# A change to a kernel

A Trainium2 kernel in raw Bass. Each change is traced through the code before it is run; then its result is given, and at the end why.

## The inputs

From the reference program:

~~~python
D_MODEL = 1024
BATCH = 1
SEQ = 2048
DEPTH = 1
CTX_LEN = 256
GRID_W = 64
W_LRU = D_MODEL // 2
W_POOL = D_MODEL // 4
W_CONF = D_MODEL // 4
W_MIX = W_LRU + W_POOL + W_CONF
LRU_HEADS = 8
LRU_HD = W_LRU // LRU_HEADS
LRU_CONV = 4
LRU_C = 8.0
POOL_WINDOWS = (2, 4, 8, 16)
POOL_GROUPS = len(POOL_WINDOWS)
POOL_GD = W_POOL // POOL_GROUPS
CONF_K = 31
IN_WIDTHS = (W_LRU, W_LRU, W_POOL, W_POOL, W_CONF, W_CONF, W_CONF)
N_IN = sum(IN_WIDTHS)
IN_SPLITS = tuple(int(v) for v in np.cumsum(IN_WIDTHS)[:-1])
EPS = 1e-6
LN_EPS = 1e-5
kernel_name = "hybrid_lru_pool_conformer_dit"
~~~

The reference program's inputs, by name, type and shape:

~~~text
x: float32 [1, 2048, 1024]
c: float32 [1, 1024]
ctx: float32 [1, 256, 1024]
c_ctx: float32 [1024]
w_mod: float32 [1, 1024, 3072]
b_mod: float32 [1, 3072]
g_pre: float32 [1, 1024]
w_in: float32 [1, 1024, 2304]
lru_conv_w: float32 [1, 4, 512]
lru_conv_b: float32 [1, 512]
lru_wa: float32 [1, 2, 8, 64, 64]
lru_ba: float32 [1, 2, 512]
lru_wx: float32 [1, 2, 8, 64, 64]
lru_bx: float32 [1, 2, 512]
lru_lambda: float32 [1, 2, 512]
pool_w: float32 [1, 4, 64, 64]
pool_scale: float32 [1, 256]
conf_dw: float32 [1, 31, 256]
conf_dw_b: float32 [1, 256]
conf_ln_g: float32 [1, 256]
conf_ln_b: float32 [1, 256]
conf_pw: float32 [1, 256, 256]
w_out: float32 [1, 1024, 1024]
g_post: float32 [1, 1024]
~~~

## The kernel

This version passes the check below. Parts that the changes do not touch are left out, as marked.

~~~python
import concourse.bass as bass
from concourse import mybir
from contextlib import ExitStack
P = 128
D = 1024
SEQ = 2048
CTX = 256
KD = D // P
CH = 512
NCH = SEQ // CH
TPC = CH // P
NT_IN = 18
V_LRU, G_LRU, V_POOL, G_POOL, V_CONF, GG_CONF, G_CONF = 0, 4, 8, 10, 12, 14, 16
N_LRU = 4
CONF_K = 31
HALO = CONF_K // 2
PH = 8
EPS = 1e-6
LN_EPS = 1e-5
PAR = {}
_n = 0
for _name, _w in (("c", 16), ("b_mod", 16), ("g_pre", 8), ("lru_ba", 8), ("lru_bx", 8), ("lam", 8),
# ... lines 23 to 26 left out
N_PAR = _n
ORDER = [0, 1, 12, 14, 13, 15, 2, 3, 8, 9, 4, 5, 6, 7, 10, 11, 16, 17]
UNITS = [(o, c) for c in range(NCH) for o in (0, 1)] + [(o, c) for o in range(2, NT_IN) for c in range(NCH)]
N_CU = N_LRU
def unit_of(tile, chunk):
    return N_CU + UNITS.index((ORDER.index(tile), chunk))
STEPS = N_LRU * (NCH + 1)
PIECES = ["ctx", 1, 0, NCH - 1, 2]
LAST_PIECE = [0, 3, 4, 4, 4]
LAST_USE = [0, 3, NCH, NCH, 3]
CONF_FIRST = 3
GATES_AFTER = [8 + 2 * min(q, CONF_FIRST) + 3 * max(q - CONF_FIRST, 0) for q in range(STEPS)]
CONF_JOBS = [(i, c) for i in (0, 1) for c in range(NCH)]
TAPS_IN_STEP = [13, 14, 17, 14, 13]
def tap_plan():
    taps = [(j, k) for j in range(len(CONF_JOBS)) for k in range(CONF_K)]
    plan = [[] for _ in range(STEPS)]
    for q in range(CONF_FIRST, STEPS):
        n = TAPS_IN_STEP[q % (NCH + 1)] if q + 1 < STEPS else len(taps)
        plan[q], taps = taps[:n], taps[n:]
    first = [min(q for q in range(STEPS) if (j, 0) in plan[q]) for j in range(len(CONF_JOBS))]
    last = [max(q for q in range(STEPS) if (j, CONF_K - 1) in plan[q]) for j in range(len(CONF_JOBS))]
    return plan, first, last
TAPS_BEHIND = 5
SIDE_BEHIND = ("mu", "pmm", "pw", "pool")
TAP_PLAN, JOB_FIRST, JOB_LAST = tap_plan()
JOB_LOAD = [CONF_FIRST - 1, CONF_FIRST] + [JOB_LAST[j - 2] + 1 for j in range(2, len(CONF_JOBS))]
assert all(l < f for l, f in zip(JOB_LOAD, JOB_FIRST))
def splits_before(q):
    t, s = divmod(q, NCH + 1)
    return (2 * NCH + 1) * t + (2 * s - 1 if s else 0)
def mixer_kernel(nc, x, ctx, par, w_mod, b_gate, g_post, w_in, gate_w, pool_w, conf_pw, w_out,
# ... lines 59 to 61 left out
    ACT = mybir.ActivationFunctionType
    ALU = mybir.AluOpType
    es = ExitStack()
    with es:
        base = (nc.sbuf_base + 31) // 32 * 32
        end = nc.sbuf_usable_end
        def at(name, shape, off, dt=f32):
            return nc.alloc_sbuf_tensor_at(name, shape, dt, offset=off)
        class Area:
            def __init__(self, off, limit):
                self.off, self.limit = off, limit
            def take(self, name, shape, dt=f32):
                t = at(name, shape, self.off, dt)
                n = 4
                for v in shape[1:]:
                    n *= v
                self.off += (n + 31) // 32 * 32
                assert self.off <= self.limit, (name, self.off, self.limit)
                return t
# ... lines 81 to 87 left out
        wraw = fixed.take("wraw", [P, KD, P])
# ... lines 89 to 108 left out
        sph = a3.take("sph", [P, 2, CH], f32r)
        spl = a3.take("spl", [P, 2, CH], f32r)
# ... lines 111 to 132 left out
        py = a4.take("py", [P, CH])
# ... lines 134 to 160 left out
        def col(i, n=1):
            return sml[:, i:i + n]
# ... lines 163 to 172 left out
        def par_col(name, i=0, n=1):
            return prm[:, PAR[name] + i:PAR[name] + i + n]
        bank = [es.enter_context(nc.psum_tensor(f"bank{i}", [P, CH], f32)) for i in range(8)]
# ... lines 176 to 183 left out
        def sem(name):
            return es.enter_context(nc.semaphore(name))
# ... lines 186 to 195 left out
        s_wr, s_whi, s_wlo = sem("w_raw_in"), sem("w_hi"), sem("w_lo")
# ... lines 197 to 200 left out
        s_sh, s_sl, s_pg, s_sig = sem("split_hi"), sem("split_lo"), sem("gates_done"), sem("sigmoids")
# ... lines 202 to 224 left out
        GROUPS = [("ctx", CTX // P)] + [(c, TPC) for c in range(NCH)]
        def tiles_before(g):
            return 0 if g == 0 else CTX // P + TPC * (g - 1)
        def group_cols(g):
            return (c3, c3 + CTX) if g == 0 else ((g - 1) * CH, g * CH)
        def rows(g, i, k0, k1):
            if g == 0:
                return cbuf[:, i, k0:k1, :]
            a = (g - 1) * CH + i * P
            return xg[:, k0:k1, a:a + P]
        def low_place(g, k):
            return hcl[:, k, :] if g == 0 else xTl[:, k, (g - 1) * CH:g * CH]
        def slices(ap):
            return ap.rearrange("p (k j) -> p k j", j=P)
        def early_w(t):
            if t < 2:
                return wh[:, t], wl[:, t]
            a = c3 + CTX + (t - 2) * P
            return xTh[:, :, a:a + P], ewl[:, t - 2]
        W_JOBS = [(t, early_w(t)) for t in range(4)] + [(ORDER[o], (wh[:, o % 2], wl[:, o % 2])) for o in range(2, NT_IN)]
        def w_slot_free(w):
            if w < 4:
                return 0
            o = w - 2 - 2
            return N_CU + max(n for n, (oo, c) in enumerate(UNITS) if oo == o) + 1
        def w_job_of(o):
            return o if o < 2 else o + 2
        def step_chunks(s):
            return (None, None) if s == 0 else (s - 1, NCH - s)
        def xc_piece(c):
            return xc[:, 0:CTX] if c is None or c == "ctx" else xc[:, CTX + c * CH:CTX + (c + 1) * CH]
        LN_JOBS = list(range(NCH))
        POOL_JOBS = [(i, c) for c in range(NCH) for i in (0, 1)]
        rest = [("unit", n) for n in range(GATES_AFTER[-1] + 1, len(UNITS))]
        TAIL, rest = rest[:-2], rest[-2:]
        side = [("wo", k) for k in range(KD)]
        side[3:3], side[6:6] = [("gmm", 0)], [("gmm", 1)]
        side += [("item", k) for k in range(KD)]
        for c in range(NCH + 1):
            now, before = c < NCH, c > 0
            steps = [("mu", c) if now else None, ("swish", c - 1) if before else None,
                     ("pmm", 2 * c - 1) if before else None, ("pool", 2 * c) if now else None,
                     rest.pop(0) if rest and now else None, ("var", c) if now else None, ("pw", c - 1) if before else None,
                     ("pool", 2 * c + 1) if now else None, ("pmm", 2 * c) if now else None,
                     rest.pop(0) if rest and now else None]
            if c == 1:
                TAIL.append(("gate", 0))
            for token in [token for token in steps if token]:
                TAIL.append(token)
                if c and side and token[0] in SIDE_BEHIND:
                    TAIL.append(side.pop(0))
        TAIL += side
        assert not rest
        ITEMS = [(c, k) for c in range(NCH) for k in range(KD)]
        TILES = [(c, i) for c in range(NCH) for i in range(TPC)]
        STAGE5 = []
        for n, (c, i) in enumerate(TILES):
            STAGE5.append(("tile", n))
            if c + 1 < NCH:
                STAGE5 += [("item", (c + 1) * KD + m) for m in range(3 * i, min(3 * i + 3, KD))]
        @block.sync
        def _(sp):
            sp.dma_start(prm[:], par).then_inc(s_par, 16)
            def load_rows(g):
                src = ctx if g == 0 else x[(g - 1) * CH:g * CH, :]
                for i in range(GROUPS[g][1]):
                    sp.dma_start(rows(g, i, 0, KD), src[i * P:(i + 1) * P, :].rearrange("p (k j) -> p k j", j=P)).then_inc(s_xin[g], 16)
            def load_pos(g):
                if g >= 2:
                    sp.wait_ge(s_pad, TPC * (g - 1))
                sp.dma_start(posr[:], pos_row[g - 1]).then_inc(s_pr, 16)
            def load_w(w):
                if w >= 1:
                    sp.wait_ge(s_wlo, w)
                sp.dma_start(wraw[:], w_in[W_JOBS[w][0]]).then_inc(s_wr, 16)
            def store_out(n):
                sp.wait_ge(s_of, n + 1)
                sp.dma_start(out[n * P:(n + 1) * P, :], tout[:, n % 2, :]).then_inc(s_out[n % 2], 16)
# ... lines 303 to 321 left out
            def store_u(U):
                sp.wait_ge(s_ev, U + 1)
                if U < N_CU:
                    dst, n = uc_dram[U], CTX
                else:
                    o, c = UNITS[U - N_CU]
                    dst, n = u_dram[ORDER[o], :, c * CH:(c + 1) * CH], CH
                sp.dma_start(dst, ustage[:, U % 2, 0:n]).then_inc(s_us[U % 2], 16)
# ... lines 330 to 339 left out
            def load_item(n):
                c, k = ITEMS[n]
                if n >= 3:
                    sp.wait_ge(s_zl, n - 2)
                if c == 0 and k == 4:
                    sp.wait_ge(s_pys, 32)
                if c == 0 and k == 6:
                    sp.wait_ge(s_lys, 32)
                sp.dma_start(yb[:, n % 3, :], y_dram[k, :, c * CH:(c + 1) * CH]).then_inc(s_yg[n % 3], 16)
                gt = (G_LRU + k) if k < 4 else (G_POOL + k - 4) if k < 6 else (G_CONF + k - 6)
                sp.dma_start(gb[:, n % 3, :], u_dram[gt, :, c * CH:(c + 1) * CH]).then_inc(s_yg[n % 3], 16)
            def load_wo(k):
                if k >= 2:
                    sp.wait_ge(s_wol, k - 1)
                sp.dma_start(wor[:, k % 2, :], w_out[k * P:(k + 1) * P, :]).then_inc(s_wor[k % 2], 16)
            for kind, n in TAIL:
                if kind == "gate":
                    sp.wait_ge(s_pu, N_CU + len(UNITS))
                    sp.wait_ge(s_wlo, len(W_JOBS))
                    sp.wait_ge(s_ys, 64 * N_LRU)
                    for b in range(2):
                        sp.wait_ge(s_us[b], 16 * (N_CU + len(UNITS)) // 2)
                    load_wo(0)
                    load_wo(1)
# ... lines 364 to 400 left out
            for b in range(2):
                sp.wait_ge(s_out[b], 16 * len(TILES) // 2)
        @block.gpsimd
        def _(pool):
            g = nc.gpsimd
            def round_hi(dst, src):
                return g.tensor_scalar(dst, src, 1.0, 1.0, ALU.mult, ALU.mult)
            g.memset(ident[:], 0.0).then_inc(s_id, 1)
# ... lines 409 to 411 left out
            def add_rows(gi):
                pool.wait_ge(s_xin[gi], 16 * TPC)
                pool.wait_ge(s_pr, 16 * gi)
                for i in range(TPC):
                    r = rows(gi, i, 0, KD // 2)
                    g.tensor_tensor(out=r, in0=r, in1=slices(posr[:, i, :]), op=ALU.add).then_inc(s_pad, 1)
            def hi_group(gi, ks=range(KD)):
                a, b = group_cols(gi)
                for k in ks:
                    idx = 8 * gi + k
                    pool.wait_ge(s_f, idx + 1)
                    if gi == NCH and k == 0:
                        pool.wait_ge(s_pu, N_CU)
                    round_hi(xTh[:, k, a:b], fbuf[:, idx % 4, 0:b - a]).then_inc(s_hh, 1)
            first, second = range(0, KD // 2), range(KD // 2, KD)
            add_rows(1)
# ... lines 428 to 440 left out
            def load_gate_w(t):
                if t:
                    pool.wait_ge(s_gwl, 2 * t)
                g.dma_start(gwr[:], gate_w[t]).then_inc(s_gw, 16)
            def load_v(p):
                t, j = divmod(p, NCH + 1)
                if p >= 2:
                    pool.wait_ge(s_cv, p - 1)
                c = PIECES[j]
                if c == "ctx":
                    pool.wait_ge(s_us[t % 2], 16 * (t // 2 + 1))
                    g.dma_start(vbuf[:, p % 2, 2:2 + CTX], uc_dram[t]).then_inc(s_v[p % 2], 16)
                else:
                    a, b = max(c * CH - 2, 0), min((c + 1) * CH + 1, SEQ)
                    U = unit_of(V_LRU + t, NCH - 1)
                    for back in (0, 1):
                        pool.wait_ge(s_us[(U - back) % 2], 16 * ((U - back) // 2 + 1))
                    off = a - (c * CH - 2)
                    g.dma_start(vbuf[:, p % 2, off:off + b - a], u_dram[V_LRU + t, :, a:b]).then_inc(s_v[p % 2], 16)
            def gate_w_hi(t):
                pool.wait_ge(s_gw, 16 * (t + 1))
                if t:
                    pool.wait_ge(s_pg, (NCH + 1) * t)
                else:
                    pool.wait_ge(s_gz, 2)
                for i, h in enumerate((slice(0, 64), slice(64, 128))):
                    round_hi(gwh[h, :, h], gwr[h]).then_inc(s_gwh, 1)
                    pool.wait_ge(s_gwh, 2 * t + i + 1)
            def split_hi(q):
                t, s = divmod(q, NCH + 1)
                pool.wait_ge(s_cv, (NCH + 1) * t + LAST_PIECE[s] + 1)
                if q:
                    pool.wait_ge(s_pg, q)
                f, b = step_chunks(s)
                if s == 0:
                    round_hi(sph[:, 0, 0:CTX], xc_piece(None)).then_inc(s_sh, 1)
                else:
                    round_hi(sph[:, 0, :], xc_piece(f)).then_inc(s_sh, 1)
                    round_hi(sph[:, 1, :], xc_piece(b)).then_inc(s_sh, 1)
            def gated_input(q):
                s = q % (NCH + 1)
                f, b = step_chunks(s)
                n = CTX if s == 0 else CH
                for d, c in enumerate((f, b)):
                    pool.wait_ge(s_sig, 4 * q + d + 3)
                    I = Ib[:, d, 0:n]
                    g.tensor_tensor(out=I, in0=I, in1=xc_piece(c), op=ALU.mult).then_inc(s_ix, 1)
            def add_y(q):
                t, s = divmod(q, NCH + 1)
                if s < 3:
                    return
                for d, c in enumerate(step_chunks(s)):
                    pool.wait_ge(s_st, 2 * q + d + 1)
                    yc = yrow[:, c * CH:(c + 1) * CH]
                    g.tensor_tensor(out=yc, in0=yc, in1=Qb[:, d, :], op=ALU.add).then_inc(s_ya, 1)
                pool.wait_ge(s_ya, 4 * t + 2 * (s - 3) + 2)
                for c in step_chunks(s):
                    g.dma_start(y_dram[t, :, c * CH:(c + 1) * CH], yrow[:, c * CH:(c + 1) * CH]).then_inc(s_ys, 16)
            def load_conf(j):
# ... lines 500 to 503 left out
                for tile in (V_CONF + i, GG_CONF + i):
                    U = unit_of(tile, min(c + 1, NCH - 1))
                    for back in (0, 1):
                        pool.wait_ge(s_us[(U - back) % 2], 16 * ((U - back) // 2 + 1))
                a, b = max(c * CH - HALO, 0), min((c + 1) * CH + HALO, SEQ)
                off = a - (c * CH - HALO)
                g.dma_start(cz[:, off:off + b - a], u_dram[V_CONF + i, :, a:b]).then_inc(s_cl[j % 2], 16)
                g.dma_start(cg[:, off:off + b - a], u_dram[GG_CONF + i, :, a:b]).then_inc(s_cl[j % 2], 16)
            def store_conf(j):
                i, c = CONF_JOBS[j]
                pool.wait_ge(s_ct, j + 1)
                g.dma_start(cv_dram[i, :, c * CH:(c + 1) * CH], cgb[:, j % 2, 0:CH]).then_inc(s_cst[j % 2], 16)
            load_gate_w(0)
            load_v(0)
            load_v(1)
            gate_w_hi(0)
            split_hi(0)
            load_v(2)
            load_v(3)
            for q in range(STEPS):
                t, s = divmod(q, NCH + 1)
                more = t + 1 < N_LRU
                here, after = (NCH + 1) * t, (NCH + 1) * (t + 1)
                if s == NCH and more:
                    gate_w_hi(t + 1)
                if s == 1:
                    load_v(here + 4)
                if q + 1 < STEPS:
                    split_hi(q + 1)
                if s == 2 and more:
                    load_gate_w(t + 1)
                    load_v(after)
                    load_v(after + 1)
                if s == NCH and more:
                    load_v(after + 2)
                gated_input(q)
                add_y(q)
                if s == NCH and more:
                    load_v(after + 3)
                for j in range(len(CONF_JOBS)):
                    if JOB_LOAD[j] == q:
                        load_conf(j)
                for j in range(len(CONF_JOBS)):
                    if JOB_LAST[j] == q:
                        store_conf(j)
            pool.wait_ge(s_ys, 64 * N_LRU)
            for b in range(2):
                pool.wait_ge(s_cst[b], 16 * len(CONF_JOBS) // 2)
            g.memset(pwr[:], 0.0).then_inc(s_twz, 1)
            g.memset(onesk[:], 1.0 / 256.0).then_inc(s_twz, 1)
# ... lines 554 to 557 left out
            pool.wait_ge(s_tw, 48)
            round_hi(pwh[:], pwr[:]).then_inc(s_twh, 1)
            round_hi(cwh[:], cwr[:]).then_inc(s_twh, 1)
            W2 = CH + 2 * PH
            def load_pool(n):
                i, c = POOL_JOBS[n]
                if n:
                    pool.wait_ge(s_pd, n)
                U = unit_of(V_POOL + i, NCH - 1)
                for back in (0, 1):
                    pool.wait_ge(s_us[(U - back) % 2], 16 * ((U - back) // 2 + 1))
                a, b = max(c * CH - PH, 0), min((c + 1) * CH + PH, SEQ)
                off = a - (c * CH - PH)
                if c == 0:
                    g.memset(pv[:, 0:PH], 0.0).then_inc(s_pool, 1)
                if c == NCH - 1:
                    g.memset(pv[:, PH + CH:], 0.0).then_inc(s_pool, 1)
                g.dma_start(pv[:, off:off + b - a], u_dram[V_POOL + i, :, a:b]).then_inc(s_pvi, 16)
            def load_ln(n):
                if n:
                    pool.wait_ge(s_zc, 2 * n)
                g.dma_start(la[:], cv_dram[:, :, n * CH:(n + 1) * CH].rearrange("i p n -> p i n")).then_inc(s_la, 16)
            def zero_waits(n):
                return sum((c == 0) + (c == NCH - 1) for i, c in POOL_JOBS[:n + 1])
            def pool_sums(n):
                pool.wait_ge(s_pool, zero_waits(n))
                pool.wait_ge(s_pvi, 16 * (n + 1))
                h = slice(64, 128)
                g.tensor_tensor(out=pa[:, 0:W2 - 1], in0=pv[:, 0:W2 - 1], in1=pv[:, 1:W2], op=ALU.add).then_inc(s_pa, 1)
                pool.wait_ge(s_pa, n // 2 + 1)
                g.tensor_tensor(out=pb[h, 0:W2 - 3], in0=pa[h, 0:W2 - 3], in1=pa[h, 2:W2 - 1], op=ALU.add).then_inc(s_psm, 1)
                pool.wait_ge(s_psm, n // 2 + 1)
            def pool_hi(n):
                pool.wait_ge(s_pd, n + 1)
                if n:
                    pool.wait_ge(s_pmm, n)
                round_hi(pdh[:], py[:]).then_inc(s_pdh, 1)
            def ln_hi(n):
                for m in range(2):
                    pool.wait_ge(s_lsi, 2 * n + m + 1)
                    if n and m == 0:
                        pool.wait_ge(s_lpw, 2 * n)
                    round_hi(lsh[:, m, :], lr[:, n % 2, m, :]).then_inc(s_lhi, 1)
            def z_hi(n):
                c, k = ITEMS[n]
                pool.wait_ge(s_z, n + 1)
                if c >= 2 and k == 0:
                    pool.wait_ge(s_om, TPC * (c - 1))
                round_hi(zh[:, c % 2, k, :], yb[:, n % 3, :]).then_inc(s_zh, 1)
            load_ln(0)
            load_pool(0)
            for kind, n in TAIL:
                if kind == "mu":
                    pool_sums(2 * n)
                    if n + 1 < NCH:
                        load_ln(n + 1)
                if kind == "pool":
                    pool_hi(n)
                    if n + 1 < len(POOL_JOBS):
                        load_pool(n + 1)
                if kind == "swish":
                    ln_hi(n)
# ... lines 620 to 633 left out
        def _(act):
# ... lines 635 to 640 left out
            def w_hi(w):
                act.wait_ge(s_wr, 16 * (w + 1))
                if w_slot_free(w):
                    act.wait_ge(s_pu, w_slot_free(w))
                if w in (2, 3):
                    act.wait_ge(s_mod, 8)
                a.activation(W_JOBS[w][1][0], wraw[:], ACT.Copy).then_inc(s_whi, 1)
            def squares(gi):
                for i in range(GROUPS[gi][1]):
                    T = tiles_before(gi) + i
                    if gi == 0:
                        if i == 0:
                            act.wait_ge(s_xin[0], 16 * (CTX // P))
                    else:
                        act.wait_ge(s_pad, TPC * (gi - 1) + i + 1)
# ... lines 656 to 664 left out
            def root(gi):
                act.wait_ge(s_ssum, gi + 1)
                n = GROUPS[gi][1]
                a.activation(rst[:, 0:n], ssq[:, 0:n], ACT.Sqrt, bias=epsc, scale=1.0 / D).then_inc(s_sd, 1)
            def modulate(gi, ks=range(KD)):
                n = GROUPS[gi][1] * P
                so = mo + (16 if gi == 0 else 0)
                for k in ks:
                    idx = 8 * gi + k
                    act.wait_ge(s_tp, idx + 1)
                    if idx >= 4:
                        act.wait_ge(s_hh, idx - 3)
                        act.wait_ge(s_hl, idx - 3)
                    a.activation(fbuf[:, idx % 4, 0:n], tp[idx % 4][:, 0:n], ACT.Identity,
                                 scale=col(so + k), bias=col(so + 8 + k)).then_inc(s_f, 1)
            def evac(U):
                act.wait_ge(s_pu, U + 1)
                if U >= 2:
                    act.wait_ge(s_us[U % 2], 16 * (U // 2))
                n = CTX if U < N_CU else CH
                a.activation(ustage[:, U % 2, 0:n], pu[U % 2][:, 0:n], ACT.Copy).then_inc(s_ev, 1)
            def sigmoids(q):
                t, s = divmod(q, NCH + 1)
                n = CTX if s == 0 else CH
                act.wait_ge(s_pg, q + 1)
                for d in range(2):
                    r = gr[q % 2][d][:, 0:n]
                    a.activation(r, r, ACT.Sigmoid, bias=par_col("lru_ba", 4 * d + t)).then_inc(s_sig, 1)
                for d in range(2):
                    if q:
                        act.wait_ge(s_st, 2 * (q - 1) + d + 1)
                    a.activation(Ib[:, d, 0:n], gi_[d][:, 0:n], ACT.Sigmoid,
                                 bias=par_col("lru_bx", 4 * d + t)).then_inc(s_sig, 1)
            def decays(q):
                t, s = divmod(q, NCH + 1)
                n = CTX if s == 0 else CH
                for d in range(2):
                    kc = 4 * d + t
                    act.wait_ge(s_sig, 4 * q + d + 1)
                    if s == 0 and t or s == 4:
                        act.wait_ge(s_ya, 4 * t if s == 0 else 4 * t + 2)
                    r = gr[q % 2][d][:, 0:n]
                    a.activation(Ab[:, d, 0:n], r, ACT.Exp, scale=kn[:, kc:kc + 1]).then_inc(s_aq, 1)
                    a.activation(Qb[:, d, 0:n], r, ACT.Exp, scale=k2[:, kc:kc + 1]).then_inc(s_aq, 1)
                    a.activation(r, r, ACT.Tanh, scale=kp[:, kc:kc + 1]).then_inc(s_exp, 1)
            def roots(q):
                s = q % (NCH + 1)
                n = CTX if s == 0 else CH
                for d in range(2):
                    act.wait_ge(s_m2, 2 * q + d + 1)
                    r = gr[q % 2][d][:, 0:n]
                    a.activation(r, r, ACT.Sqrt).then_inc(s_rt, 1)
            def conf_sigmoid(j):
                i, c = CONF_JOBS[j]
                lo = HALO if c == 0 else 0
                hi = CH + HALO if c == NCH - 1 else CH + 2 * HALO
                act.wait_ge(s_cl[j % 2], 32 * (j // 2 + 1))
                cg = cgb[:, j % 2, :]
                a.activation(cg[:, lo:hi], cg[:, lo:hi], ACT.Sigmoid).then_inc(s_cgs, 1)
# ... lines 724 to 754 left out
            def unit_side(n):
                if n % 4 == 0 and n // 4 + 3 < len(W_JOBS):
                    w_hi(n // 4 + 3)
                evac(N_CU + n)
# ... lines 759 to 777 left out
            def pool_evac(m):
                i, c = POOL_JOBS[m]
                act.wait_ge(s_pmm, m + 1)
                if m:
                    act.wait_ge(s_pys, 16 * m)
                a.activation(pyo[:], pmb[m % 2][:], ACT.Copy, scale=par_col("pool_scale", i)).then_inc(s_pye, 1)
            def ln_squares(m):
                for i in range(2):
                    act.wait_ge(s_zc, 2 * m + i + 1)
                    if m and i == 0:
                        act.wait_ge(s_var, m)
                    a.activation(lq[:, i, :], lr[:, m % 2, i, :], ACT.Square).then_inc(s_lsq, 1)
            def ln_root(m):
                act.wait_ge(s_var, m + 1)
                if m:
                    act.wait_ge(s_lzn, 2 * m)
                a.activation(lsd[:], lvar[:], ACT.Sqrt, bias=lnepsc).then_inc(s_lsd, 1)
            def ln_swish(m):
                for i in range(2):
                    act.wait_ge(s_lzn, 2 * m + i + 1)
                    z = lr[:, m % 2, i, :]
                    a.activation(z, z, ACT.Silu, scale=par_col("ln_g", i),
                                 bias=par_col("ln_b", i)).then_inc(s_lsi, 1)
            def conf_evac(m):
                for i in range(2):
                    act.wait_ge(s_lpw, 2 * m + i + 1)
                    if m and i == 0:
                        act.wait_ge(s_lys, 32 * m)
                    a.activation(ly[:, i, :], lpo[i][:], ACT.Copy).then_inc(s_lye, 1)
            def out_weights_hi(k):
                act.wait_ge(s_wor[k % 2], 16 * (k // 2 + 1))
                if k == 0:
                    act.wait_ge(s_pu, N_CU + len(UNITS))
                a.activation(woh[:, k, :], wor[:, k % 2, :], ACT.Copy).then_inc(s_woh, 1)
            def gate_silu(m):
                act.wait_ge(s_yg[m % 3], 32 * (m // 3 + 1))
                a.activation(gb[:, m % 3, :], gb[:, m % 3, :], ACT.Silu).then_inc(s_sg, 1)
# ... lines 815 to 847 left out
        def _(dve):
            v = nc.vector
            chain = [0]
            def link(ins):
                chain[0] += 1
                ins.then_inc(s_dve, 1)
                dve.wait_ge(s_dve, chain[0])
            def stt(out, in0, sc, in1, op0, op1):
                return v.scalar_tensor_tensor(out=out, in0=in0, scalar=sc, in1=in1, op0=op0, op1=op1)
# ... lines 857 to 872 left out
            link(v.tensor_scalar(k2, sr, -16.0, None, ALU.mult))
            v.tensor_scalar(kn, sr, -8.0, None, ALU.mult).then_inc(s_kl, 1)
            def w_lo(w):
                dve.wait_ge(s_whi, w + 1)
                h, l = W_JOBS[w][1]
                v.tensor_tensor(out=l, in0=wraw[:], in1=h.bitcast(f32), op=ALU.subtract).then_inc(s_wlo, 1)
            def add_cols(gi):
                dve.wait_ge(s_xin[gi], 16 * TPC)
                dve.wait_ge(s_posc, 16)
                for i in range(TPC):
                    r = rows(gi, i, KD // 2, KD)
                    v.tensor_tensor(out=r, in0=r, in1=slices(posc[:]), op=ALU.add).then_inc(s_pcd, 1)
            def normalise(gi):
                n = GROUPS[gi][1]
                dve.wait_ge(s_sq, tiles_before(gi) + n)
                v.tensor_tensor(out=ssq[:, 0:n], in0=sq2[:, 0:2 * n:2], in1=sq2[:, 1:2 * n:2], op=ALU.add).then_inc(s_ssum, 1)
                dve.wait_ge(s_sd, gi + 1)
                link(v.reciprocal(rst[:, 4:4 + n], rst[:, 0:n]))
                for i in range(n):
                    r = rows(gi, i, 0, KD)
                    ins = v.tensor_scalar(r, r, rst[:, 4 + i:5 + i], None, ALU.mult)
                ins.then_inc(s_xh, 1)
            def lo_group(gi, ks=range(KD)):
                a, b = group_cols(gi)
                for k in ks:
                    idx = 8 * gi + k
                    dve.wait_ge(s_hh, idx + 1)
                    v.tensor_tensor(out=low_place(gi, k), in0=fbuf[:, idx % 4, 0:b - a],
                                    in1=xTh[:, k, a:b].bitcast(f32), op=ALU.subtract).then_inc(s_hl, 1)
            def mod_rows(blocks):
                for m in blocks:
                    dve.wait_ge(s_mod, 2 * m + 2)
                    v.tensor_copy(mrow[:, m * CH:(m + 1) * CH], bank[4 + m][0:2, :]).then_inc(s_mrow, 1)
            def scales():
                dve.wait_ge(s_modT, 4)
                m = bank[0][:, 0:32].rearrange("p (m s) -> p s m", s=2)
                for s, off in ((0, mo), (1, mo + 16)):
                    link(stt(col(off, 8), m[:, s, 8:16], 1.0, par_col("b_mod", 8, 8), ALU.add, ALU.add))
                    link(v.tensor_tensor(out=col(off, 8), in0=col(off, 8), in1=par_col("g_pre", 0, 8), op=ALU.mult))
                    link(v.tensor_tensor(out=col(off + 8, 8), in0=m[:, s, 0:8], in1=par_col("b_mod", 0, 8), op=ALU.add))
                v.memset(carry, 0.0).then_inc(s_sc, 1)
            first, second = range(0, KD // 2), range(KD // 2, KD)
            w_lo(0)
            normalise(0)
            w_lo(1)
            mod_rows((0, 1))
            add_cols(1)
# ... lines 920 to 922 left out
            lo_group(0)
            w_lo(2)
            lo_group(1, first)
            add_cols(2)
            lo_group(1, second)
            w_lo(3)
            normalise(2)
            add_cols(3)
            for gi in range(2, NCH + 1):
                lo_group(gi, first)
                if gi < NCH:
                    normalise(gi + 1)
                if gi + 2 <= NCH:
                    add_cols(gi + 2)
                lo_group(gi, second)
            w_lo(4)
            def gate_w_lo(t):
                for i, h in enumerate((slice(0, 64), slice(64, 128))):
                    dve.wait_ge(s_gwh, 2 * t + i + 1)
                    v.tensor_tensor(out=gwl[h, :, h], in0=gwr[h], in1=gwh[h, :, h].bitcast(f32),
                                    op=ALU.subtract).then_inc(s_gwl, 1)
            def conv(p):
                t, j = divmod(p, NCH + 1)
                c = PIECES[j]
                n = CTX if c == "ctx" else CH
                dst = xc_piece(c)
                vb = vbuf[:, p % 2, :]
                if c in ("ctx", 0):
                    link(v.memset(vb[:, 0:2], 0.0))
                if c in ("ctx", NCH - 1):
                    link(v.memset(vb[:, 2 + n:3 + n], 0.0))
                dve.wait_ge(s_v[p % 2], 16 * (p // 2 + 1))
                if t:
                    dve.wait_ge(s_ix, 2 * ((NCH + 1) * (t - 1) + LAST_USE[j] + 1))
                w = [par_col("conv_w", 4 * t + i) for i in range(4)]
                link(v.tensor_scalar(dst, vb[:, 0:n], w[0], par_col("conv_b", t), ALU.mult, ALU.add))
                link(stt(dst, vb[:, 1:1 + n], w[1], dst, ALU.mult, ALU.add))
                link(stt(dst, vb[:, 2:2 + n], w[2], dst, ALU.mult, ALU.add))
                stt(dst, vb[:, 3:3 + n], w[3], dst, ALU.mult, ALU.add).then_inc(s_cv, 1)
                dve.wait_ge(s_cv, p + 1)
            def split_lo(q):
                s = q % (NCH + 1)
                f, b = step_chunks(s)
                for d, c in enumerate((f,) if s == 0 else (f, b)):
                    n = CTX if s == 0 else CH
                    dve.wait_ge(s_sh, splits_before(q) + d + 1)
                    v.tensor_tensor(out=spl[:, d, 0:n], in0=xc_piece(c), in1=sph[:, d, 0:n].bitcast(f32),
                                    op=ALU.subtract).then_inc(s_sl, 1)
            def one_minus_a2(q):
                n = CTX if q % (NCH + 1) == 0 else CH
                for d in range(2):
                    dve.wait_ge(s_exp, 2 * q + d + 1)
                    r = gr[q % 2][d][:, 0:n]
                    stt(r, Qb[:, d, 0:n], 1.0, r, ALU.add, ALU.mult).then_inc(s_m2, 1)
            def scans(q):
                t, s = divmod(q, NCH + 1)
                n = CTX if s == 0 else CH
                for d, c in enumerate(step_chunks(s)):
                    dve.wait_ge(s_rt, 2 * q + d + 1)
                    dve.wait_ge(s_ix, 2 * q + d + 1)
                    I = Ib[:, d, 0:n]
                    link(v.tensor_tensor(out=I, in0=I, in1=gr[q % 2][d][:, 0:n], op=ALU.mult))
                    if s in (1, 2):
                        if t:
                            dve.wait_ge(s_ys, 64 * t)
                        o = yrow[:, c * CH:(c + 1) * CH]
                    else:
                        o = Qb[:, d, 0:n]
                    A, B, O = Ab[:, d, 0:n], I, o
                    if d:
                        A, B, O = A[:, ::-1], B[:, ::-1], o[:, ::-1]
                    ins = v.tensor_tensor_scan(out=O, data0=A, data1=B, initial=0.0 if s == 0 else carry[:, d:d + 1],
                                               op0=ALU.mult, op1=ALU.add)
                    if s == NCH:
                        ins.then_inc(s_st, 1)
                    else:
                        link(ins)
                        last = o[:, 0:1] if d else o[:, n - 1:n]
                        v.tensor_copy(carry[:, d:d + 1], last).then_inc(s_st, 1)
                        dve.wait_ge(s_st, 2 * q + d + 1)
            def glu(j):
                i, c = CONF_JOBS[j]
                lo = HALO if c == 0 else 0
                hi = CH + HALO if c == NCH - 1 else CH + 2 * HALO
                dve.wait_ge(s_cgs, j + 1)
                cz, cg = czb[:, j % 2, :], cgb[:, j % 2, :]
                link(v.tensor_tensor(out=cz[:, lo:hi], in0=cz[:, lo:hi], in1=cg[:, lo:hi], op=ALU.mult))
                if c == 0:
                    link(v.memset(cz[:, 0:HALO], 0.0))
                if c == NCH - 1:
                    link(v.memset(cz[:, CH + HALO:], 0.0))
            def tap(j, k):
                if k == 0:
                    glu(j)
                i, c = CONF_JOBS[j]
                cz, acc = czb[:, j % 2, :], cgb[:, j % 2, 0:CH]
                w = par_col("conf_dw", CONF_K * i + k)
                if k == 0:
                    link(v.tensor_scalar(acc, cz[:, 0:CH], w, par_col("conf_dw_b", i), ALU.mult, ALU.add))
                elif k < CONF_K - 1:
                    link(stt(acc, cz[:, k:k + CH], w, acc, ALU.mult, ALU.add))
                else:
                    stt(acc, cz[:, k:k + CH], w, acc, ALU.mult, ALU.add).then_inc(s_ct, 1)
            conv(0)
            gate_w_lo(0)
            split_lo(0)
            conv(1)
            done_w = 5
            for q in range(STEPS):
                t, s = divmod(q, NCH + 1)
                here, after = (NCH + 1) * t, (NCH + 1) * (t + 1)
                if s == NCH and t + 1 < N_LRU:
                    gate_w_lo(t + 1)
                if s == 0:
                    conv(here + 2)
                    conv(here + 3)
                if s == 1:
                    conv(here + 4)
                if q + 1 < STEPS:
                    split_lo(q + 1)
                behind = min(TAPS_BEHIND, len(TAP_PLAN[q]))
                ahead = len(TAP_PLAN[q]) - behind
                for j, k in TAP_PLAN[q][:ahead]:
                    tap(j, k)
                one_minus_a2(q)
                for j, k in TAP_PLAN[q][ahead:]:
                    tap(j, k)
                scans(q)
                upto = GATES_AFTER[q + 1] if q + 1 < STEPS else GATES_AFTER[-1] + 1
                while done_w < len(W_JOBS) and 4 * (done_w - 3) < upto:
                    w_lo(done_w)
                    done_w += 1
                if s == NCH - 1 and t + 1 < N_LRU:
                    conv(after)
                if s == NCH and t + 1 < N_LRU:
                    conv(after + 1)
            dve.wait_ge(s_twh, 2)
            v.tensor_tensor(out=pwl[:], in0=pwr[:], in1=pwh[:].bitcast(f32), op=ALU.subtract).then_inc(s_twl, 1)
            v.tensor_tensor(out=cwl[:], in0=cwr[:], in1=cwh[:].bitcast(f32), op=ALU.subtract).then_inc(s_twl, 1)
            def pool_diff(n):
                i, c = POOL_JOBS[n]
# ... lines 1064 to 1077 left out
                for h, w, src in ((slice(0, 64), w_lo_, pa), (slice(64, 128), w_hi_, pb)):
# ... lines 1079 to 1082 left out
                    if c == NCH - 1:
                        link(v.tensor_tensor(out=src[h, o + CH - 8:o + CH], in0=src[h, o + CH - 8:o + CH],
                                             in1=prm[h, PAR["pool_edge"] + 16 * i + 8:PAR["pool_edge"] + 16 * i + 16], op=ALU.mult))
                    ins = stt(py[h, :], src[h, o:o + CH], 1.0 / w, pv[h, PH:PH + CH], ALU.mult, ALU.subtract)
                ins.then_inc(s_pd, 1)
                dve.wait_ge(s_pdh, n + 1)
                v.tensor_tensor(out=pdl[:], in0=py[:], in1=pdh[:].bitcast(f32), op=ALU.subtract).then_inc(s_pdl, 1)
            def ln_centre(n):
                dve.wait_ge(s_mu, n + 1)
                for i in range(2):
                    v.tensor_tensor(out=lr[:, n % 2, i, :], in0=la[:, i, :], in1=lmu[:], op=ALU.subtract).then_inc(s_zc, 1)
            def ln_norm(n):
                dve.wait_ge(s_lsd, n + 1)
                link(v.reciprocal(lsd[:], lsd[:]))
                for i in range(2):
                    z = lr[:, n % 2, i, :]
                    v.tensor_tensor(out=z, in0=z, in1=lsd[:], op=ALU.mult).then_inc(s_lzn, 1)
            def ln_lo(n):
                for i in range(2):
                    dve.wait_ge(s_lhi, 2 * n + i + 1)
                    v.tensor_tensor(out=lsl[:, i, :], in0=lr[:, n % 2, i, :], in1=lsh[:, i, :].bitcast(f32),
                                    op=ALU.subtract).then_inc(s_llo, 1)
            def out_weights_lo(k):
                dve.wait_ge(s_woh, k + 1)
                v.tensor_tensor(out=wol[:, k, :], in0=wor[:, k % 2, :], in1=woh[:, k, :].bitcast(f32),
                                op=ALU.subtract).then_inc(s_wol, 1)
            def z_item(n):
                c, k = ITEMS[n]
                dve.wait_ge(s_sg, n + 1)
                z = yb[:, n % 3, :]
                v.tensor_tensor(out=z, in0=z, in1=gb[:, n % 3, :], op=ALU.mult).then_inc(s_z, 1)
                if n == 0:
                    dve.wait_ge(s_gmm, 2)
                dve.wait_ge(s_zh, n + 1)
                v.tensor_tensor(out=zl[:, c % 2, k, :], in0=z, in1=zh[:, c % 2, k, :].bitcast(f32),
                                op=ALU.subtract).then_inc(s_zl, 1)
            for kind, n in TAIL:
                if kind == "pool":
                    pool_diff(n)
                if kind == "mu":
                    ln_centre(n)
                if kind == "var":
                    ln_norm(n)
                if kind == "swish":
                    ln_lo(n)
                if kind == "unit" and n % 4 == 0 and done_w < len(W_JOBS):
                    w_lo(done_w)
                    done_w += 1
                if kind == "gate":
                    for b in range(2):
                        dve.wait_ge(s_us[b], 16 * (N_CU + len(UNITS)) // 2)
                    v.tensor_copy(crep[:], cs[:, 0:16:2].unsqueeze(2).to_broadcast([P, KD, P])).then_inc(s_cr, 1)
                if kind == "wo":
                    out_weights_lo(n)
                if kind == "item":
                    z_item(n)
            dve.wait_ge(s_gpo, 32)
# ... lines 1140 to 1163 left out
        def _(pe):
            mm = nc.tensor.matmul
            def mm3(out, wh_, wl_, xh_, xl_, first, last):
                mm(out, wh_, xh_, start=first, stop=False)
                mm(out, wh_, xl_, start=False, stop=False)
                return mm(out, wl_, xh_, start=False, stop=last)
# ... lines 1170 to 1183 left out
            def transposes(gi, ks=range(KD)):
                pe.wait_ge(s_xh, gi + 1)
                if gi == 0:
                    pe.wait_ge(s_id, 2)
                for k in ks:
                    idx = 8 * gi + k
                    if idx >= 4:
                        pe.wait_ge(s_f, idx - 3)
                    for i in range(GROUPS[gi][1]):
                        ins = nc.tensor.transpose(tp[idx % 4][:, i * P:(i + 1) * P],
                                                  rows(gi, i, k, k + 1)[:, 0, :], ident[:])
                    ins.then_inc(s_tp, 1)
            def project(U, h, l, xh, xl, n):
                if U >= 2:
                    pe.wait_ge(s_ev, U - 1)
                for k in range(KD):
                    ins = mm3(pu[U % 2][:, 0:n], h[:, k, :], l[:, k, :], xh[:, k], xl[:, k], k == 0, k == KD - 1)
                ins.then_inc(s_pu, 1)
            def unit(n):
                o, c = UNITS[n]
                w = w_job_of(o)
                pe.wait_ge(s_wlo, w + 1)
                pe.wait_ge(s_hl, 8 * (c + 2))
                cols = slice(c * CH, (c + 1) * CH)
                project(N_CU + n, wh[:, o % 2], wl[:, o % 2], xTh[:, :, cols], xTl[:, :, cols], CH)
            def gates(q):
                t, s = divmod(q, NCH + 1)
                n = CTX if s == 0 else CH
                if s == 0:
                    pe.wait_ge(s_gwl, 2 * t + 2)
                pe.wait_ge(s_sl, splits_before(q + 1))
                if q:
                    pe.wait_ge(s_sig, 4 * q)
# ... lines 1217 to 1228 left out
            for U in range(N_CU):
                pe.wait_ge(s_wlo, U + 1)
                h, l = early_w(U)
                project(U, h, l, xTh[:, :, c3:c3 + CTX], hcl[:], CTX)
# ... lines 1233 to 1248 left out
            for kind, n in TAIL:
                if kind == "unit":
                    unit(n)
                if kind == "mu":
# ... lines 1253 to 1256 left out
                    else:
                        pe.wait_ge(s_st, 2 * STEPS)
                    for i in range(2):
                        ins = mm(lmu[:], onesk[:], la[:, i, :], start=(i == 0), stop=(i == 1))
# ... lines 1261 to 1285 left out
                if kind == "gmm":
                    pe.wait_ge(s_cr, 1)
                    pe.wait_ge(s_wg, 64)
                    pe.wait_ge(s_ev, N_CU + len(UNITS))
                    for k in range(KD):
                        ins = mm(gob[n][:], crep[:, k, :], wg[:, k, n * CH:(n + 1) * CH], start=(k == 0), stop=(k == KD - 1))
                    ins.then_inc(s_gmm, 1)
            pe.wait_ge(s_wol, KD)
            pe.wait_ge(s_ev, N_CU + len(UNITS))
            pe.wait_ge(s_lye, 2 * NCH)
            pe.wait_ge(s_pye, 2 * NCH)
# ... lines 1297 to 1307 left out
def position_tables():
    import numpy as np
    q = D // 4
    omega = (np.float32(1.0) / (np.float32(10000.0) ** (np.arange(q, dtype=np.float32) / np.float32(q)))).astype(np.float32)
    def enc(p):
        ang = p.astype(np.float32)[:, None] * omega[None, :]
        return np.concatenate([np.sin(ang), np.cos(ang)], axis=-1).astype(np.float32)
    row = enc(np.arange(SEQ) // 64).reshape(NCH, TPC, P, D // 2).transpose(0, 2, 1, 3)
    return np.ascontiguousarray(row), enc(np.arange(P) % 64)
def pool_edges():
    import numpy as np
    e = np.ones((P, 2, 2, PH), np.float32)
    for i, h, w in ((0, 0, 2), (0, 1, 4), (1, 0, 8), (1, 1, 16)):
        for t in range(PH):
            e[64 * h:64 * h + 64, i, 0, t] = w / min(w, t + w // 2)
            back = PH - t
            e[64 * h:64 * h + 64, i, 1, t] = w / min(w, back + w // 2)
    return e.reshape(P, 32)
def kernel(**inputs):
# ... lines 1327 to 1331 left out
    def cols(v):
        return v.reshape(-1, P).T
# ... lines 1334 to 1356 left out
    for name, v in arrays.items():
        v = np.ascontiguousarray(v)
        feed[f"in_{name}"] = v
        args.append(nc.dram_tensor(f"in_{name}", v.shape, mb.dt.from_np(v.dtype), kind="ExternalInput").ap())
    for name, shape in (("u", (NT_IN, P, SEQ)), ("uc", (N_LRU, P, CTX)), ("cv", (2, P, SEQ)), ("y", (KD, P, SEQ))):
        args.append(nc.dram_tensor(f"scratch_{name}", shape, f32, kind="Internal").ap())
    args.append(nc.dram_tensor("out_0", (SEQ, D), f32, kind="ExternalOutput").ap())
# ... lines 1364 to 1367 left out
~~~

## The check

Each version is built for the chip and then run in the instruction-level simulator with its race detector on. The run must end, and the outputs must be finite and agree with the reference within bounds. A version can fail by a data race, a semaphore race, a deadlock, NaN or inf, wrong values, a read of memory that it has not written, or a refusal by the build. The simulator fills memory that was never written with NaN and refuses most reads of bytes that still belong to an earlier tile.

## Change 1, to the kernel above

~~~diff
--- before.py
+++ after.py
@@ -35,9 +35,9 @@
 LAST_PIECE = [0, 3, 4, 4, 4]
 LAST_USE = [0, 3, NCH, NCH, 3]
 CONF_FIRST = 3
-GATES_AFTER = [8 + 2 * min(q, CONF_FIRST) + 3 * max(q - CONF_FIRST, 0) for q in range(STEPS)]
+GATES_AFTER = [8 + 2 * min(q, CONF_FIRST) + 13 * max(q - CONF_FIRST, 0) // 5 for q in range(STEPS)]
 CONF_JOBS = [(i, c) for i in (0, 1) for c in range(NCH)]
-TAPS_IN_STEP = [13, 14, 17, 14, 13]
+TAPS_IN_STEP = [13, 14, 18, 16, 13]
 def tap_plan():
     taps = [(j, k) for j in range(len(CONF_JOBS)) for k in range(CONF_K)]
     plan = [[] for _ in range(STEPS)]
@@ -256,22 +256,21 @@
         LN_JOBS = list(range(NCH))
         POOL_JOBS = [(i, c) for c in range(NCH) for i in (0, 1)]
         rest = [("unit", n) for n in range(GATES_AFTER[-1] + 1, len(UNITS))]
-        TAIL, rest = rest[:-2], rest[-2:]
-        side = [("wo", k) for k in range(KD)]
-        side[3:3], side[6:6] = [("gmm", 0)], [("gmm", 1)]
+        TAIL, rest = rest[:-8], rest[-8:]
+        side = [("gate", 0)] + [("wo", k) for k in range(KD)]
+        side[4:4], side[7:7] = [("gmm", 0)], [("gmm", 1)]
         side += [("item", k) for k in range(KD)]
         for c in range(NCH + 1):
             now, before = c < NCH, c > 0
             steps = [("mu", c) if now else None, ("swish", c - 1) if before else None,
-                     ("pmm", 2 * c - 1) if before else None, ("pool", 2 * c) if now else None,
+                     ("pmm", 2 * c - 1) if before else None, rest.pop(0) if rest and now else None,
+                     ("pool", 2 * c) if now else None,
                      rest.pop(0) if rest and now else None, ("var", c) if now else None, ("pw", c - 1) if before else None,
                      ("pool", 2 * c + 1) if now else None, ("pmm", 2 * c) if now else None,
                      rest.pop(0) if rest and now else None]
-            if c == 1:
-                TAIL.append(("gate", 0))
             for token in [token for token in steps if token]:
                 TAIL.append(token)
-                if c and side and token[0] in SIDE_BEHIND:
+                if not rest and side and token[0] in SIDE_BEHIND:
                     TAIL.append(side.pop(0))
         TAIL += side
         assert not rest
@@ -466,17 +465,19 @@
                 for i, h in enumerate((slice(0, 64), slice(64, 128))):
                     round_hi(gwh[h, :, h], gwr[h]).then_inc(s_gwh, 1)
                     pool.wait_ge(s_gwh, 2 * t + i + 1)
-            def split_hi(q):
+            def split(q):
                 t, s = divmod(q, NCH + 1)
                 pool.wait_ge(s_cv, (NCH + 1) * t + LAST_PIECE[s] + 1)
                 if q:
                     pool.wait_ge(s_pg, q)
-                f, b = step_chunks(s)
-                if s == 0:
-                    round_hi(sph[:, 0, 0:CTX], xc_piece(None)).then_inc(s_sh, 1)
-                else:
-                    round_hi(sph[:, 0, :], xc_piece(f)).then_inc(s_sh, 1)
-                    round_hi(sph[:, 1, :], xc_piece(b)).then_inc(s_sh, 1)
+                n = CTX if s == 0 else CH
+                pieces = step_chunks(s)[0:1] if s == 0 else step_chunks(s)
+                for d, c in enumerate(pieces):
+                    round_hi(sph[:, d, 0:n], xc_piece(c)).then_inc(s_sh, 1)
+                for d, c in enumerate(pieces):
+                    pool.wait_ge(s_sh, splits_before(q) + d + 1)
+                    g.tensor_tensor(out=spl[:, d, 0:n], in0=xc_piece(c), in1=sph[:, d, 0:n].bitcast(f32),
+                                    op=ALU.subtract).then_inc(s_sl, 1)
             def gated_input(q):
                 s = q % (NCH + 1)
                 f, b = step_chunks(s)
@@ -513,13 +514,19 @@
                 i, c = CONF_JOBS[j]
                 pool.wait_ge(s_ct, j + 1)
                 g.dma_start(cv_dram[i, :, c * CH:(c + 1) * CH], cgb[:, j % 2, 0:CH]).then_inc(s_cst[j % 2], 16)
+            def w_lo(w):
+                pool.wait_ge(s_whi, w + 1)
+                h, l = W_JOBS[w][1]
+                g.tensor_tensor(out=l, in0=wraw[:], in1=h.bitcast(f32), op=ALU.subtract).then_inc(s_wlo, 1)
             load_gate_w(0)
             load_v(0)
+            w_lo(4)
             load_v(1)
             gate_w_hi(0)
-            split_hi(0)
+            split(0)
             load_v(2)
             load_v(3)
+            done_w = 5
             for q in range(STEPS):
                 t, s = divmod(q, NCH + 1)
                 more = t + 1 < N_LRU
@@ -529,14 +536,19 @@
                 if s == 1:
                     load_v(here + 4)
                 if q + 1 < STEPS:
-                    split_hi(q + 1)
+                    split(q + 1)
                 if s == 2 and more:
                     load_gate_w(t + 1)
                     load_v(after)
-                    load_v(after + 1)
                 if s == NCH and more:
                     load_v(after + 2)
                 gated_input(q)
+                upto = GATES_AFTER[q + 1] if q + 1 < STEPS else GATES_AFTER[-1] + 1
+                while done_w < len(W_JOBS) and 4 * (done_w - 3) < upto:
+                    w_lo(done_w)
+                    done_w += 1
+                if s == 3 and more:
+                    load_v(after + 1)
                 add_y(q)
                 if s == NCH and more:
                     load_v(after + 3)
@@ -607,6 +619,9 @@
             load_ln(0)
             load_pool(0)
             for kind, n in TAIL:
+                if kind == "unit" and n % 4 == 0 and done_w < len(W_JOBS):
+                    w_lo(done_w)
+                    done_w += 1
                 if kind == "mu":
                     pool_sums(2 * n)
                     if n + 1 < NCH:
@@ -935,7 +950,6 @@
                 if gi + 2 <= NCH:
                     add_cols(gi + 2)
                 lo_group(gi, second)
-            w_lo(4)
             def gate_w_lo(t):
                 for i, h in enumerate((slice(0, 64), slice(64, 128))):
                     dve.wait_ge(s_gwh, 2 * t + i + 1)
@@ -960,14 +974,6 @@
                 link(stt(dst, vb[:, 2:2 + n], w[2], dst, ALU.mult, ALU.add))
                 stt(dst, vb[:, 3:3 + n], w[3], dst, ALU.mult, ALU.add).then_inc(s_cv, 1)
                 dve.wait_ge(s_cv, p + 1)
-            def split_lo(q):
-                s = q % (NCH + 1)
-                f, b = step_chunks(s)
-                for d, c in enumerate((f,) if s == 0 else (f, b)):
-                    n = CTX if s == 0 else CH
-                    dve.wait_ge(s_sh, splits_before(q) + d + 1)
-                    v.tensor_tensor(out=spl[:, d, 0:n], in0=xc_piece(c), in1=sph[:, d, 0:n].bitcast(f32),
-                                    op=ALU.subtract).then_inc(s_sl, 1)
             def one_minus_a2(q):
                 n = CTX if q % (NCH + 1) == 0 else CH
                 for d in range(2):
@@ -1025,9 +1031,7 @@
                     stt(acc, cz[:, k:k + CH], w, acc, ALU.mult, ALU.add).then_inc(s_ct, 1)
             conv(0)
             gate_w_lo(0)
-            split_lo(0)
             conv(1)
-            done_w = 5
             for q in range(STEPS):
                 t, s = divmod(q, NCH + 1)
                 here, after = (NCH + 1) * t, (NCH + 1) * (t + 1)
@@ -1038,8 +1042,6 @@
                     conv(here + 3)
                 if s == 1:
                     conv(here + 4)
-                if q + 1 < STEPS:
-                    split_lo(q + 1)
                 behind = min(TAPS_BEHIND, len(TAP_PLAN[q]))
                 ahead = len(TAP_PLAN[q]) - behind
                 for j, k in TAP_PLAN[q][:ahead]:
@@ -1048,10 +1050,6 @@
                 for j, k in TAP_PLAN[q][ahead:]:
                     tap(j, k)
                 scans(q)
-                upto = GATES_AFTER[q + 1] if q + 1 < STEPS else GATES_AFTER[-1] + 1
-                while done_w < len(W_JOBS) and 4 * (done_w - 3) < upto:
-                    w_lo(done_w)
-                    done_w += 1
                 if s == NCH - 1 and t + 1 < N_LRU:
                     conv(after)
                 if s == NCH and t + 1 < N_LRU:
@@ -1125,9 +1123,6 @@
                     ln_norm(n)
                 if kind == "swish":
                     ln_lo(n)
-                if kind == "unit" and n % 4 == 0 and done_w < len(W_JOBS):
-                    w_lo(done_w)
-                    done_w += 1
                 if kind == "gate":
                     for b in range(2):
                         dve.wait_ge(s_us[b], 16 * (N_CU + len(UNITS)) // 2)
~~~

### Trace

1. The hunks, in order.
 - Constants: `GATES_AFTER` gets slope 13/5 after step 3. `TAPS_IN_STEP` becomes 13, 14, 18, 16, 13.
 - TAIL build: `rest` keeps 8 units instead of 2. `("gate", 0)` becomes the head of `side`, a third pop point appears, and `side` is released on `not rest`.
 - Pool `split`: the low half of the split moves to Pool (`sph`, `spl`, `xc`, `s_sh`, `s_sl`).
 - Pool `w_lo`: `w_lo` for w >= 4 moves to Pool (`wraw`, `wh`, `wl`, `s_whi`, `s_wlo`), before `load_v(1)`, in the step loop and in TAIL.
 - `load_v(after + 1)` moves from s == 2 to s == 3.
 - Vector: `w_lo(4)`, `split_lo`, the step-loop `w_lo` and the TAIL `w_lo` are removed.

2. Tap plan. The cumulative counts from q = 3 are 16, 29, 42, 56, 74, 90, 103, 116, 130, 148, 164, 177, 190, 204, 222, 238, 248. Job starts at 0, 31, 62, ... fall in q = 3, 5, 7, 9, 11, 13, 15, 17. Lasts fall in 5, 7, 9, 11, 13, 15, 17, 19. `JOB_LOAD` is 2, 3, 6, 8, 10, 12, 14, 16, each below its first, so the assert holds. `load_conf` waits on units 9 and 13 for job 0 and on 17 and 21 for job 4. `GATES_AFTER[3]` = 14 and `GATES_AFTER[11]` = 34 place those units early enough.

3. `GATES_AFTER` by hand: 8, 10, 12, 14, 16, 19, 21, 24, 27, 29, ..., and q = 19 gives 14 + 208//5 = 55. `rest` is then units 56..71, sixteen of them. The TAIL prefix is 56..63 and `rest` is 64..71.

4. Pool `w_lo`: can Pool starve PE? Unit n uses job n//4 + 2. Pool at step q-1 finishes every w with `4 * (done_w - 3) < GATES_AFTER[q]`. For q = 9 the limit is 29, so w reaches 10, while unit 29 needs job 9. For q = 1 the limit is 10, so w = 5, while unit 10 needs job 4, done before the loop. At q = 19 the limit 56 gives w up to 16. TAIL units 56, 60 and 64 then supply 17, 18 and 19. The job count of 20 is met.

5. Can Vector's and Pool's increments of `s_wlo` be confused? Pool's `w_lo(4)` waits `s_whi` 5. ACT's `w_hi(4)` waits `s_wr` 80, and `load_w(4)` waits `s_wlo` 4, which is Vector's four. The first Pool increment therefore follows all of Vector's. Reuse of `wl` is covered by `act.wait_ge(s_pu, w_slot_free(w))` ahead of `s_whi`.

6. Pool `split`: `spl` is rewritten only after `pool.wait_ge(s_pg, q)`. Each subtract waits `s_sh` at `splits_before(q) + d + 1`, the completion wait that the Trainium skill's GPSIMD page requires where another core's writes are read. Operands are SBUF only, which Pool can reach. `conv` overwrites `xc` only after `s_ix`, and that chain (`s_sig`, `s_pg`, `s_sl`) follows the split reads.

7. Vector lost `w_lo(4)`, and with it the wait on `s_whi` 5 before `conv(0)`. Vector still waits `s_hh` up to 40 in `lo_group`, and `hi_group` of the last group waits `s_pu` 4, so ACT's modulates and the context units are done. `xc` is written after `s_v`. What the areas overlay is in left-out lines, so nothing is concluded from them.

8. `load_v(after + 1)` at s == 3 waits for unit 27 when t + 1 = 2, at q = 8. Unit 27 precedes gates(9) at 29, and w = 8 was done at q = 5. `conv(after + 1)` runs at the end of Vector's s == 4, so the load comes first.

9. TAIL build. The `steps` list is built before the token loop, so its pops are already done when `if not rest` is tested. c = 0 pops 64, 65 and 66; c = 1 pops 67, 68 and 69, leaving two. Building c = 2 pops 70 and 71, so `rest` is empty before any c = 2 token is appended. Is the gate then placed ahead of units 70 and 71? The first token is `("mu", 2)`, which is in `SIDE_BEHIND`, and `side.pop(0)` is `("gate", 0)`. The resulting order is mu 2, gate 0, swish 1, pmm 3, wo 0, unit 70, pool 4, wo 1, unit 71, var 2, pw 1, wo 2. The gate and two `wo` tokens stand before unit 71. In the old list both held units were popped at c = 0, and the gate came at c == 1, behind them.

10. What does the gate need? SP runs `sp.wait_ge(s_pu, N_CU + len(UNITS))` = 76, then `s_wlo`, then `s_ys`, then `s_us[b]` at 16*76//2 = 608 on both parities, and only then `load_wo(0)`. Those 608 counts include the stores of U = 74 and 75, issued by `store_u` after `sp.wait_ge(s_ev, U + 1)`.

11. Can PE reach 76? Unit 70 is U = 74 and waits `s_ev` 73. Unit 71 is U = 75 and waits `s_ev` 74, so evacuations through U = 73 suffice. `pmm` 3 needs work placed before the gate. `s_pu` may therefore reach 76.

12. Can `s_us` reach 608? ACT meets wo 0 before unit 70. `out_weights_hi(0)` waits `act.wait_ge(s_wor[0], 16)`, which only `load_wo(0)` supplies, behind SP's gate. Evacuation of U = 74 and 75 sits in `unit_side(70)` and `unit_side(71)`, later in ACT's stream. So SP waits for stores, the stores wait for `s_ev` 75 and 76, ACT waits for `s_wor`, and `s_wor` waits for SP.

13. ACT's and SP's TAIL dispatch is partly left out. If SP also stores at unit tokens, its gate alone waits on stores that come later in its own stream. Could ACT evacuate 70 and 71 before its TAIL? Then it could not first run `pool_evac`, which raises `s_pye`, and PE's `pmm` 2 and 3, ahead of unit 70 in TAIL order, wait for `s_pye`. The printed code offers no early path. Vector's gate also waits `s_us` 608, so `pool_diff(4)` behind it stops too.

14. Weighing: the moved splits and weight remainders close on `s_sh`, `s_pg` and `s_whi`. The unseen area overlays leave only a possible race. The gate placed before units 70 and 71 is a cycle on every schedule that follows TAIL order. The forecast is a hang in the tail, with SP and Vector held at `s_us` and ACT at `s_wor`.

Verdict before the run: it deadlocks (chance of passing: 4 in 100).

### Result

The version deadlocked.

~~~text
DeadlockException: Deadlock detected!
simulate(): machine quiescent with 5 timeline(s) still parked — deadlock:
  Core 0: SP waits for an instruction of its own.
  Core 0: SP is stuck at I-355 (EventSemaphore, just before kernel.py:353): u_stored0 (Sem141) is 592 and must be >= 608. SP I-367 (DMACopy, kernel.py:328) would add 16, but comes 9 instructions after this wait, on the same engine.
  Core 0: ACT is stuck at I-2424 (EventSemaphore, just before kernel.py:826): wo_in0 (Sem196) is 0 and must be >= 16. SP I-356 (DMACopy, kernel.py:353) would add 16, but comes 1 instruction after I-355, where SP is stuck; 3 more instructions would add to it.
  Core 0: DVE is stuck at I-4150 (EventSemaphore, just before kernel.py:1129): u_stored0 (Sem141) is 592 and must be >= 608. SP I-367 (DMACopy, kernel.py:328) would add 16, but comes 9 instructions after I-355, where SP is stuck.
  Core 0: PL is stuck at I-1262 (EventSemaphore, just before kernel.py:406): pool_diff (Sem190) is 4 and must be >= 5. DVE I-4162 (TensorScalarPtr, kernel.py:871) would add 1, but comes 7 instructions after I-4150, where DVE is stuck; 3 more instructions would add to it.
  Core 0: PE is stuck at I-7259 (EventSemaphore, just before kernel.py:1162): ln_lo (Sem183) is 2 and must be >= 4. DVE I-4153 (TensorTensor, kernel.py:1101) would add 1, but comes 2 instructions after I-4150, where DVE is stuck; 5 more instructions would add to it.
~~~

## Trying a fix

Steps 9 and 12 found it: SP at I-355 needs 608 in `u_stored0`, which has 592, and its own I-367 comes later; ACT waits for `wo_in0`. The side list must wait until unit 71 stands in `TAIL`, not merely until `rest` is empty.

~~~diff
--- before.py
+++ after.py
@@ -271,5 +271,5 @@
             for token in [token for token in steps if token]:
                 TAIL.append(token)
-                if not rest and side and token[0] in SIDE_BEHIND:
+                if ("unit", len(UNITS) - 1) in TAIL and side and token[0] in SIDE_BEHIND:
                     TAIL.append(side.pop(0))
         TAIL += side
~~~

At c = 2 the first side token now follows pw 1, behind units 70 and 71, so evacuations and stores through U = 75 precede every wait of the gate. The `wo` and `gmm` tokens still fit among the remaining steps, and all items follow them. The left-out dispatch may tie an item to an earlier place, and left-out overlays may hide a race with the moved work. The printed waits favour a pass. Chance of passing: 76 in 100.

The patched version passed the check.

The run confirms that the gate behind unit 71 removes the hang and that nothing it hid then fails the check; the patched version was not run on a chip. The patch cures the fault. The gate moves from behind mu 2 to behind pw 1, and no item stands among the steps any more. Placing the gate directly behind unit 71 is another possible mend, not tried.

## Why change 1 failed

The rule comes from the code: a wait cannot be met by work that its own stream issues later, and a unit popped from `rest` into `steps` is not yet in `TAIL`. Before the change both held units were popped at c = 0 and `if c == 1` placed the gate behind them. A chip would hang as well, since SP waits for its own later store (not run).

The trace in hindsight. Step 9 decided it, by seeing that the pops precede the appends. Steps 10 to 12 gave a cycle through ACT, whose wait the message shows, and step 13 named, as a condition, the shorter one that the message reports, SP alone. Step 13 left open whether SP stores at unit tokens, because that dispatch is left out; the message settles it. Its forecast that `pool_diff(4)` stops is confirmed as well. Step 4 is false in one detail: `n//4 + 2` names the job of unit n only from unit 8 on, since `w_job_of` gives the first eight units job 0 or 1; nothing turned on it. The area overlays of step 7 rested on left-out lines. The patched version changes only the release condition and keeps the moved splits and `w_lo`; its pass settles that doubt for the simulator, not for a chip.

To carry over. When a token list releases barrier-like work on a queue being empty, check whether the items have been emitted or only popped into a pending list, and place the barrier behind the work that its waits count, both in its own stream and in the stream of every engine that this work passes through.
